# A change to a kernel

A Trainium2 kernel in raw Bass. Each change is traced through the code before it is run; then its result is given, and at the end why.

## The inputs

From the reference program:

~~~python
D_MODEL = 1024
BATCH = 1
SEQ = 256
DEPTH = 1
CHUNK = 64
MIX_WIDTH = D_MODEL
POOL_WIDTH = D_MODEL // 2
POOL_GROUPS = 4
POOL_GROUP_DIM = POOL_WIDTH // POOL_GROUPS
POOL_WINDOWS = (2, 4, 8, 16)
GDN_WIDTH = MIX_WIDTH - POOL_WIDTH
GDN_HEADS = 4
GDN_HEAD_DIM = GDN_WIDTH // GDN_HEADS
CONV_WIDTH = 4
D_FF = 4 * D_MODEL
EPS = 1e-6
IN_WIDTH = POOL_WIDTH + 4 * GDN_WIDTH + 2 * GDN_HEADS
DEPTH_2 = 2
N_MIXERS = 2
N_LAYERS_A = (DEPTH_2 + 1) // 2
N_LAYERS_B = DEPTH_2 // 2
SGU_BLOCK = 128
SGU_WIDTH = 2 * D_MODEL
SGU_GROUPS = 16
SGU_GROUP_DIM = SGU_WIDTH // SGU_GROUPS
RWKV_HEAD_DIM = 64
RWKV_HEADS = D_MODEL // RWKV_HEAD_DIM
DECAY_LORA = 64
AAA_LORA = 64
MV_LORA = 32
GATE_LORA = 128
FFN_HIDDEN = 4 * D_MODEL
RMS_EPS = 1e-6
LN_EPS = 1e-5
GN_EPS = 64e-5
_drawn_inputs = setup_inputs
def setup_inputs(seed=0):
    out = dict(first_inputs(seed))
    for name, value in second_inputs(seed + 1).items():
        if name != "x":
            out[name + "_2"] = value
    return out
def setup_inputs(seed=0):
    import zlib
    import numpy as np
    out = dict(_drawn_inputs(seed))
    spreads = {}
    factors = {'norm_mix': 2.822,
     'gdn_norm': 6.502,
     'norm_mlp': 3.088,
     'sgu_b_in_2': 4.931,
     'sgu_ln_g_2': 3.876,
     'sgu_ln_b_2': 8.0,
     'rwkv_w_lora_a_2': 8.0,
     'rwkv_w_lora_b_2': 8.0,
     'rwkv_a0_2': 5.141,
     'rwkv_ln_g_2': 5.074,
     'rwkv_ln_b_2': 8.0}
    for name, (base, spread) in spreads.items():
        noise = np.random.default_rng([zlib.crc32(name.encode()), seed]).standard_normal(out[name].shape)
        drawn = base * np.exp(spread * noise) if base else spread * noise
        out[name] = __import__('jax').numpy.asarray(drawn.astype(out[name].dtype))
    for name, factor in factors.items():
        out[name] = (out[name] * factor).astype(out[name].dtype)
    return out
~~~

## The kernel

This version passes the check below. Parts that the changes do not touch are left out, as marked.

~~~python
from contextlib import ExitStack
import concourse.bass as bass
import numpy as np
from concourse import mybir
F32 = mybir.dt.float32
F32R = mybir.dt.float32r
ALU = mybir.AluOpType
ACT = mybir.ActivationFunctionType
AX_X = mybir.AxisListType.X
P = 128
T = 256
D = 1024
KT = D // P
# ... lines 14 to 30 left out
U_SGU = U_FFN1 + 4 * FCH
U_SGO = U_SGU + 16
U_FFN2 = U_SGO + 8
U_LORA = U_FFN2 + 4 * FCH
U_RKV = U_LORA
# ... lines 36 to 50 left out
CMATS = {}
# ... lines 52 to 76 left out
        self.engine, self.semaphore, self.n = engine, semaphore, 0
    def add(self, instruction):
        instruction.then_inc(self.semaphore, 1)
        self.n += 1
        return self.n
    def settle(self, n=None):
        self.engine.wait_ge(self.semaphore, self.n if n is None else n)
# ... lines 84 to 86 left out
def build_on(ctx, nc, dram, out, last_phase):
# ... lines 88 to 92 left out
    on = {p: PHASES.index(p) <= PHASES.index(last_phase) for p in PHASES}
    n_units = {"mixer": U_FFN1, "ffn1": U_SGU, "sgu": U_FFN2, "ffn2": U_LORA, "rwkv": U_FFN3,
# ... lines 95 to 109 left out
    act_hi, act_lo = act_parts[:, 0], act_parts[:, 1]
# ... lines 111 to 119 left out
    banks = ctx.enter_context(nc.psum_tensor("banks", [P, 4096], F32))
    bank = [banks[:, 512 * b:512 * b + 512] for b in range(8)]
# ... lines 122 to 130 left out
    def vcol(name, k=0, n=1):
        a = VECS[name][0]
        return vec[:, a + k:a + k + n]
# ... lines 134 to 148 left out
    w_used = sem("unit_used")
# ... lines 150 to 162 left out
    a_hi = sem("activation_high")
# ... lines 164 to 166 left out
    sq_done = sem("squares")
    ss_done = sem("square_sums")
    r_done = sem("scales")
    x_done, x_tile = sem("residual"), sem("residual_last_but_one")
    X_MIX, X_FFN1, X_FIN, X_SGU, X_FFN2, X_RWKV, X_FFN3 = 0, 4, 8, 12, 16, 20, 24
# ... lines 172 to 188 left out
    half_copied, unit_taken, x_added = sem("half_copied"), sem("ffn_unit_taken"), sem("ffn_part_added")
    last_tile = sem("ffn_last_tile_in_psum")
    acc_ps = sem("accumulated")
    out_used = sem("output_activation_used")
    sq_folded = sem("squares_folded")
# ... lines 194 to 204 left out
    MX.sq = carve(10328, KT, T)
# ... lines 206 to 212 left out
    MX.Kd, MX.S = carve(14424, 4, P), carve(14936, 4, P)
# ... lines 214 to 235 left out
    FFN_U = [U_FFN1, U_FFN2, U_FFN3]
# ... lines 237 to 239 left out
    FB = Buffers()
    FB.r, FB.h = carve(0, 2, T), carve(512, 2, T)
    FB.sq = carve(2048, KT, T)
# ... lines 243 to 245 left out
    FB.slots = [slot_pair[:, 0], slot_pair[:, 1], slot_arena[:], slot_own[:]]
    FFN_ORDER = []
# ... lines 248 to 250 left out
    FFN_BANK = lambda m: 2 * (m % 3)
# ... lines 252 to 254 left out
    tiles_at = lambda b: banks[:, 512 * b:512 * b + 1024].rearrange("p (t n) -> p t n", t=2)[:, :, 0:T]
    FB_AT = [14336, 10248, 14336]
    FB.r2, FB.ss = [carve(o, T) for o in FB_AT], [carve(o + T, T) for o in FB_AT]
    FB.t = [[carve(o + 512 + 512 * i, 2, T) for i in range(2)] for o in FB_AT]
    SG = Buffers()
    SG.V = carve(0, CH, SGU_E)
    SG.U = carve(4096, GT, T)
    SG.sq = [carve(4096, KT, T), carve(6144, KT, T)]
    SG.ws = carve(8192, GT, P)
    SG.bv = carve(10240, SGU_E)
    SG.T = carve(12288, GT, P)
    SG.r = [carve(14336 + T * i, T) for i in range(2)]
    SG.ss = [carve(14848 + T * i, T) for i in range(2)]
    SG.g, SG.rc = sb("gating_norms", [P, KT]), sb("gating_scales", [P, CH])
    SG.y = [carve(14848 + 512 * i, 2, T) for i in range(2)]
    SG.stats = carve(15872, CH, 4, 6)
    SG.mv = carve(15920, CH, 2)
    SG.rs = carve(15924, CH, 1)
# ... lines 273 to 279 left out
    g_done, x_folded, rc_ps, u_raw = (sem(n) for n in (
        "gating_norms", "gating_squares_folded", "gating_scales_in_psum", "u_in"))
    FFN_A = [A_FFN1, A_FFN2, A_FFN3]
    FFN_X = [X_MIX, X_SGU, X_RWKV]
    FFN_XO = [X_FFN1, X_FFN2, X_FFN3]
    FFN_G = ["norm_mlp", "norm_ffn_g0", "norm_ffn_g1"]
    FFN_H = [0, 24, 40]
# ... lines 287 to 289 left out
    SQ = {"mixer": 0, "ffn1": 7, "sgu": 8, "ffn2": 10, "rwkv": 11, "ffn3": 15, "final": 16}
# ... lines 291 to 293 left out
    h_hi2, h_lo2 = (in_arena("mixer_input_" + n, o, [P, KT, T + 2], F32R) for n, o in (("high", 14368), ("low", 12296)))
    RW = Buffers()
    RW.H = carve(0, KT, T + 1)
    RW.V = carve(0, KT, T)
    RW.XS = carve(2056, KT, T)
    RW.XK = carve(10248, KT, T)
    RW.w0, RW.lb = over_hid[:, 0:D], over_hid[:, D:2 * D]
    RW.g_lb = carve(5128, D)
    RW.IP = carve(6152, KT, CH, P)
    RW.HW = carve(6152, T)
    RW.K = carve(8200, KT, T)
    RW.sq = over_act[:, 0:UNIT].rearrange("p (a b) -> p a b", b=T)
    RW.prev = [carve(4104 + T * i, T) for i in range(2)]
    RW.A = carve(10248, KT, T)
    RW.LD = carve(12296, CH, D)
    RW.R = carve(12296, KT, T)
    RW.PC = carve(14344, KT, CH, P + 1)
    RW.HG = carve(16408, T)
    RW.a = over_hid[:, :].rearrange("p (a b) -> p a b", b=T)
    RW.la_raw = arena[:, 12288:14336]
    RW.la_sc = [carve(4104 + 4096 * i, KT, 2 * P) for i in range(2)]
    RW.omm, RW.omka, RW.kk1k = carve(16664, 48), carve(16712, 8), carve(16720, 8)
    RW.pz, RW.stats, RW.mv, RW.rs = (carve(16728, 8), carve(16736, 8, 6), carve(16784, 8, 2), carve(16800, 8, 1))
    second = lambda s, h: raw[s][:, 1024 * h:1024 * h + 1024].rearrange("p (a b) -> p a b", b=P)
    small = lambda o, n: over_act[:, o:o + 8 * n].rearrange("p (a b) -> p a b", b=n)
    RW.W5, RW.X5, RW.L5 = small(0, 32), small(256, 32), small(512, 32)
    RW.W6, RW.X6, RW.L6 = small(1024, 64), small(1536, 64), small(2048, 64)
    later = lambda s, h: over_low[s][:, 1024 * h:1024 * h + 1024].rearrange("p (a b) -> p a b", b=P)
    RW.AK = [carve(14344, 8, P), later(0, 0), carve(14344, 8, P), second(3, 1)]
    RW.RK = [carve(7176, 8, P), later(1, 1), carve(7176, 8, P), second(3, 0)]
    RW.RB = [later(3, 0), later(0, 1), second(2, 0), carve(4104, 8, P)]
    RW.WTs = [small(2560, P), later(1, 0), small(2560, P), second(2, 1)]
    RW.YN = [small(3584, RN), small(3584, RN), carve(6152, 8, RN), carve(6664, 8, RN)]
    RW.RHS, RW.SA = carve(15368, 8, RN), carve(15880, 8, RN)
    RW.BON = over_act[:, 3584:4096].rearrange("p (a b) -> p a b", b=T)
    RW.tok, RW.Z = MX.qg, sb("state", [P, 2, P])
# ... lines 330 to 332 left out
    RW.DB, RW.LB, RW.WB = blocks(arena[:, 4104:5128]), blocks(arena[:, 6152:7176]), blocks(arena[:, 7176:8200])
    RW.WTB, RW.WWB = RW.DB, RW.LB
    RW.rB = RW.Z[:].rearrange("p a b -> p (a b)")
    RW.part = RW.Z[:].rearrange("p a b -> p (a b)")
    RW.KF = [RW.tok[:].rearrange("p a b -> p (a b)").rearrange("p (a b) -> p a b", b=T), carve(4104, 2, T),
             carve(4104 + 2 * T, 2, T)]
    RW.vtok = RW.XS.rearrange("p a b -> p (a b)").rearrange("p (m n) -> p m n", m=CH)
# ... lines 340 to 382 left out
    def _(sp):
# ... lines 384 to 397 left out
        def mlp(j, after_loop=lambda: None):
            up, down = ffn_v[j]
            u0 = FFN_U[j]
            if j == 2:
                sp.wait_ge(tail_ps, ps_at(3, "SA1"))
            inner(u0, up, 0)
            if j == 2:
                sp.wait_ge(tail_ps, ps_at(3, "Y"))
            inner(u0 + 1, up, 1)
            if j == 2:
                sp.wait_ge(tail_ps, ps_at(3, "Y"))
            for m in range(2, len(FFN_ORDER)):
                if m == 6 and j == 1 and on["rwkv"]:
                    load_lora_first()
                if m == len(FFN_ORDER) - 2:
                    after_loop()
                kind, *at = FFN_ORDER[m]
                if kind == "up":
                    inner(u0 + m, up, at[0])
                else:
                    q, n = at
                    inner(u0 + m, down[:, 8 * q:8 * q + 8, :], n)
        def load_sgu():
            sp.wait_ge(x_done, X_MIX + 4)
# ... lines 422 to 424 left out
        def load_lora_first():
            sp.wait_ge(x_done, X_SGU + 4)
# ... lines 427 to 478 left out
        for i, (a, b) in enumerate(OUT_TILES):
            sp.wait_ge(x_done, n_out + i + 1)
# ... lines 481 to 483 left out
    def _(pool):
        chain = Chain(pool, pool_chain)
# ... lines 486 to 497 left out
        for g in range(NPOOL):
            src = MX.pu[:, g, :]
            for d in range(g + 1):
# ... lines 501 to 504 left out
                    dst = MX.doubling[d % 2]
                    chain.add(pool.tensor_tensor(dst[:, lo:], src[:, lo:], src[:, lo - w:T + 16 - w], ALU.add))
                    src = dst
                else:
# ... lines 509 to 517 stand in the diff
                pool.wait_ge(a_hi, A_RWKV + 16 + k + 1)
                pool.wait_ge(a_lo, A_RWKV + 16 + k + 1)
                pool.tensor_scalar(RW.XS[:, k, :], RW.H[:, k, 1:T + 1], RW.omm[:, p:p + 1], None, ALU.mult)\
                    .then_inc(xs_part, 1)
            for k in range(KT):
                pool.wait_ge(xs_done, 16 + k + 1)
                pool.wait_ge(a_hi, A_RWKV + 24 + k + 1)
                pool.tensor_tensor(act_lo[:, k, :], RW.XS[:, k, :], f32(act_hi[:, k, :]), ALU.subtract)\
# ... lines 526 to 531 stand in the diff
        def high(u, i=None):
            s = u % RING
            if type(i) is int:
                u, i = u + 4 * i, None
            if i is None:
                act.wait_ge(landed[s], landed_value(u))
                if u >= RING:
                    act.wait_ge(w_used, u - RING + 1)
            else:
                act.wait_ge(landed[s], i * 16 + landed_value(u))
                act.wait_ge(w_used, i * 4 + (u - RING + 1))
            nc.scalar.activation(whi[s][:], raw[s][:], ACT.Copy).then_inc(hi_done, 1)
        def rsqrt_of_sums(dst, ps, n, eps=EPS):
            chain.add(nc.scalar.activation(dst, ps, ACT.Ln, scale=1.0 / n, bias=eps_col(eps)))
            chain.settle()
            return nc.scalar.activation(dst, dst, ACT.Exp, scale=-0.5)
# ... lines 548 to 553 left out
        for k in range(KT):
            act.wait_ge(x_in[k // 4], 16)
            nc.scalar.activation(act_hi[:, k, :], x[:, k, :], ACT.Copy, scale=vcol("norm_mix", k)).then_inc(a_hi, 1)
        def high_half(j, t):
            act.wait_ge(landed[j] if t else half_landed[j], 16)
            nc.scalar.activation(half_of(whi[j], t), half_of(raw[j], t), ACT.Copy).then_inc(hi_done if t else hi_half, 1)
        def x_squares(h):
            hs = slice(4 * h, 4 * h + 4)
            nc.scalar.activation(MX.sq[:, hs, :], x[:, hs, :], ACT.Square).then_inc(x_squared, 1)
# ... lines 563 to 570 left out
        nc.scalar.activation(wab_hi[:], MX.wab[:], ACT.Copy).then_inc(ab_col, 1)
# ... lines 572 to 581 left out
        def silu(i):
# ... lines 583 to 585 left out
            if i < 4:
                act.wait_ge(silu_done, i + 1)
                nc.scalar.activation(MX.sq[:, 2 * i:2 * i + 2, :], kq, ACT.Square).then_inc(sq_done, 1)
        def scale_of(i):
            act.wait_ge(ss_done, 2 + i)
            rsqrt_of_sums(MX.sq[:, 2 * i:2 * i + 2, :], two(bank[4 + i % 2][:]), 1.0).then_inc(r_done, 1)
        eight = lambda ap: ap.rearrange("p (a b) -> p a b", a=8)
        def take_x(n, dst, src):
            act.wait_ge(inv_x_ps, n)
            nc.scalar.activation(dst, eight(src), ACT.Copy).then_inc(inv_x, 1)
# ... lines 596 to 605 left out
        chain.add(nc.scalar.activation(s[5], s[1], ACT.Exp, scale=-1.0))
        chain.add(nc.scalar.activation(s[4][:, 0, :], vcol("a_log", 0, 4), ACT.Exp))
        chain.settle()
        chain.add(nc.scalar.activation(s[2], s[2], ACT.Exp, scale=-1.0))
# ... lines 610 to 649 left out
        for b in range(4):
            last = nc.scalar.activation(MX.WT[:, :, 32 * b:32 * b + 32],
                                        MX.E[:, :, 0:8].rearrange("p i n -> p n i"), ACT.Copy,
                                        scale=cm[:, CMATS["quads"][0] + b:CMATS["quads"][0] + b + 1])
        last.then_inc(mx_wide, 1)
        act.wait_ge(inv_d_ps, 2)
        nc.scalar.activation(MX.W6[32:64, :, 0:32], eight(bank[5][32:64, T:2 * T]), ACT.Copy).then_inc(inv_w, 1)
# ... lines 657 to 665 left out
        for m in range(CH):
            act.wait_ge(tr_ps, 2 + m)
            nc.scalar.activation(MX.Vt[:, 4 * m:4 * m + 4, :], bank[2 + m][:].rearrange("p (a b) -> p a b", a=4),
                                 ACT.Copy).then_inc(tr_done, 1)
# ... lines 670 to 674 left out
        nc.scalar.activation(MX.S[:], bank[7][:].rearrange("p (a b) -> p a b", a=4), ACT.Copy).then_inc(step_sb, 1)
        high(12)
        for g in range(NPOOL):
# ... lines 678 to 680 left out
            nc.scalar.activation(act_hi[:, g, :], two(bank[2 + g // 2][:])[:, g % 2, :], ACT.Copy,
                                 scale=vcol("pool_scale", g)).then_inc(a_hi, 1)
# ... lines 683 to 685 left out
        for h in range(2):
            act.wait_ge(step_ps, 5 + h)
            nc.scalar.activation(MX.R[:].rearrange("p (a c) b -> p a (c b)", a=4)[:, 2 * h:2 * h + 2, :],
                                 two(bank[h][:]), ACT.Square).then_inc(sq_done, 1)
        high(13)
        for h in range(2):
            act.wait_ge(ss_done, 6 + h)
            rsqrt_of_sums(MX.rko[:, 2 * h:2 * h + 2, :], two(bank[6 + h][:]), P).then_inc(r_done, 1)
        for h in range(NGDN):
            act.wait_ge(step_sb, 5 + h)
            nc.scalar.activation(act_hi[:, 4 + h, :], MX.mix[:, h, :], ACT.Copy).then_inc(a_hi, 1)
# ... lines 697 to 703 stand in the diff
                if j == 0:
                    act.wait_ge(*((out_used, k + 1) if k < KT - 1 else (w_used, u0)))
                elif j == 1:
                    if k == 0:
                        act.wait_ge(w_used, U_SGO)
                elif k in (0, 4):
                    act.wait_ge(wo_done, k // 4 + 1)
                elif k == 6:
                    act.wait_ge(w_used, u0)
                nc.scalar.activation(act_hi[:, k, :], x[:, k, :], ACT.Copy, scale=vcol(FFN_G[j], k)).then_inc(a_hi, 1)
            if j == 2:
                high(u0 + 1)
            high(u0 + 2)
            nc.scalar.activation(FB.sq[:], x[:], ACT.Square).then_inc(sq_done, 1)
            high(u0 + 3)
            def copy_half(m):
                act.wait_ge(w_used, u0 + m + 1)
                if FFN_ORDER[m][0] == "up":
                    act.wait_ge(h_sq, 16 * j + up_before(m))
                    dst = FB.r
                else:
                    d = down_before(m)
                    if d == 14:
                        act.wait_ge(x_done, FFN_XO[j] + 1)
                    elif d >= 2:
                        act.wait_ge(x_added, 12 * j + min(d - 1, 12))
                    dst = FB.t[j][d % 2]
                nc.scalar.activation(dst, halves_at(FFN_BANK(m))[:, :, 1, :], ACT.Copy).then_inc(half_copied, 1)
            def hidden_high(m):
                i = FFN_ORDER[m][1]
                act.wait_ge(h_sq, 16 * j + i + 1)
# ... lines 735 to 740 stand in the diff
                    hidden_high(m)
                if j == 1 and on["rwkv"] and m in (14, 18):
# ... lines 743 to 755 stand in the diff
                last = nc.scalar.activation(SG.sq[1][:, k, :], x[:, k, :], ACT.Square, scale=vcol("norm_final", k))
            last.then_inc(sq_done, 1)
            high(U_SGU + 3)
            act.wait_ge(ss_done, SS["sgu"] + 1)
# ... lines 760 to 762 left out
            for g in range(4):
                high(U_SGU + 4 + 2 * g)
# ... lines 765 to 768 left out
                high(U_SGU + 5 + 2 * g)
            def gated_high(q):
# ... lines 771 to 774 left out
                nc.scalar.activation(hid_hi[:, 2 * s:2 * s + 2, :], SG.y[s][:], ACT.Copy).then_inc(h_hi, 1)
            for c in range(8):
                act.wait_ge(u_raw, c + 1)
                for t in range(2):
                    nc.scalar.activation(SG.U[:, 2 * c + t, :], SG.U[:, 2 * c + t, :], ACT.Gelu,
                                         bias=vcol("b_in_u", 2 * c + t)).then_inc(u_act, 1)
                high(U_SGU + 12 + c)
# ... lines 782 to 787 left out
            log_exp()
            for q in range(1, 8):
                if q > 1:
                    gated_high(q)
# ... lines 792 to 806 stand in the diff
            def mix_part(q, k, xs):
                p = 8 * MIXES[3 + q] + k
                nc.scalar.activation(xs[:, k, :], RW.H[:, k, 1:T + 1], ACT.Copy, scale=RW.omm[:, p:p + 1])\
                    .then_inc(xs_part, 1)
            def mixed_high(q, k, xs):
# ... lines 812 to 814 left out
                elif q:
                    act.wait_ge(w_used, U_RKV + 4 * q)
                nc.scalar.activation(act_hi[:, k, :], xs[:, k, :], ACT.Copy).then_inc(a_hi, 1)
            def take_keys(c):
                act.wait_ge(w_used, U_RKV + c + 1)
                nc.scalar.activation(RW.K[:, 2 * c:2 * c + 2, :], two(bank[c % 2][:]), ACT.Copy).then_inc(k_taken, 1)
# ... lines 821 to 828 left out
            def key_scales(c):
                act.wait_ge(kn_ps, c + 1)
                ks = RW.a[:, 2 * c:2 * c + 2, :]
# ... lines 832 to 835 left out
                nc.scalar.activation(ks, ks, ACT.Exp, scale=-0.5).then_inc(kn_done, 1)
# ... lines 837 to 851 left out
            def take_values(c):
                act.wait_ge(w_used, U_RKV + 8 + c + 1)
                nc.scalar.activation(RW.V[:, 2 * c:2 * c + 2, :], two(bank[c % 2][:]), ACT.Copy).then_inc(v_taken, 1)
# ... lines 855 to 926 left out
            def take_x(q, l):
                act.wait_ge(inv_x_ps, XD + 2 * q + l + 1)
                act.wait_ge(inv_d_ps, XD + 2 * q + l - 1)
                if l == 0:
                    nc.scalar.activation(RW.X5[:], eight(bank[0][:, 0:T]), ACT.Copy).then_inc(inv_x, 1)
                else:
                    nc.scalar.activation(RW.X6[64:P, :, :], eight(bank[0][64:P, :]), ACT.Copy).then_inc(inv_x, 1)
            def take_w(q):
                act.wait_ge(inv_d_ps, XD + 2 * q + 1)
                nc.scalar.activation(RW.W6[32:64, :, 0:32], eight(bank[1][32:64, T:2 * T]), ACT.Copy).then_inc(inv_w, 1)
            def spread(dst, src, q, done):
                for b in range(4):
                    last = nc.scalar.activation(dst[:, :, 32 * b:32 * b + 32],
                                                src[:, :, 8 * q:8 * q + 8].rearrange("p i n -> p n i"), ACT.Copy,
                                                scale=cm[:, CMATS["quads"][0] + b:CMATS["quads"][0] + b + 1])
                last.then_inc(done, 1)
            def spread_w(q):
# ... lines 944 to 949 left out
                nc.scalar.activation(RW.W5[:], w, ACT.Copy).then_inc(wide_w, 1)
                for b in range(2):
                    rows = slice(32 * b, 32 * b + 32)
                    nc.scalar.activation(RW.W6[rows, :, rows], w[rows, :, :], ACT.Copy).then_inc(wide_w, 1)
# ... lines 954 to 960 left out
            def copied(p, name, dst, src):
                act.wait_ge(tail_ps, ps_at(p, name))
                nc.scalar.activation(dst, src, ACT.Copy).then_inc(tail_act, 1)
# ... lines 964 to 975 left out
            def output_high(ks):
                for k in ks:
                    act.wait_ge(out_done, k // 2 + 1)
                    nc.scalar.activation(act_hi[:, k, :], RW.R[:, k, :], ACT.Copy).then_inc(a_hi, 1)
# ... lines 980 to 985 left out
            nc.scalar.activation(RW.L6[0:64, :, :], left[0:64, :, 64:P], ACT.Copy).then_inc(l_masked, 1)
# ... lines 987 to 1018 left out
        if on["end"]:
            mlp(2)
            for c in range(3):
                act.wait_ge(x_done, X_FFN3 + c + 1)
                nc.scalar.activation(FB.sq[:, 2 * c:2 * c + 2, :], x[:, 2 * c:2 * c + 2, :], ACT.Square).then_inc(sq_done, 1)
            act.wait_ge(x_tile, 3)
            nc.scalar.activation(FB.sq[:, 6, :], x[:, 6, :], ACT.Square).then_inc(sq_done, 1)
            act.wait_ge(x_done, X_FFN3 + 4)
            nc.scalar.activation(FB.sq[:, 7, :], x[:, 7, :], ACT.Square).then_inc(sq_done, 1)
            act.wait_ge(ss_done, SS["final"] + 1)
            rsqrt_of_sums(FB.r2[2], bank[6][:, 0:T], D).then_inc(r_done, 1)
    @block.vector
    def _(dve):
        chain = Chain(dve, dve_chain)
        def low(u, i=None):
            s = u % RING
            dve.wait_ge(hi_done, u + 1 if i is None else i * 4 + (u + 1))
            nc.vector.tensor_tensor(wlo[s][:], raw[s][:], f32(whi[s][:]), ALU.subtract).then_inc(lo_done, 1)
# ... lines 1037 to 1044 left out
        nc.vector.tensor_tensor(SG.g[:], vcol("norm_final", 0, 8), vcol("norm_mix_g0", 0, 8), ALU.mult).then_inc(g_done, 1)
        for k in range(KT):
            dve.wait_ge(x_in[k // 4], 16)
            dve.wait_ge(a_hi, A_MIX + k + 1)
# ... lines 1049 to 1059 left out
        nc.vector.tensor_tensor(MX.sq[:, 0:2, :], MX.sq[:, 0:2, :], MX.sq[:, 2:4, :], ALU.add).then_inc(sq_done, 1)
# ... lines 1061 to 1252 left out
        for g in range(NPOOL):
            dve.wait_ge(a_hi, A_OUT + 2 * (g // 2) + 2)
            nc.vector.scalar_tensor_tensor(act_lo[:, g, :], two(bank[2 + g // 2][:])[:, g % 2, :], vcol("pool_scale", g),
                                           f32(act_hi[:, g, :]), ALU.mult, ALU.subtract).then_inc(a_lo, 1)
# ... lines 1257 to 1259 left out
        dve.wait_ge(sq_done, 7)
# ... lines 1261 to 1267 left out
        for h in range(NGDN):
            dve.wait_ge(a_hi, A_OUT + 4 + h + 1)
            nc.vector.tensor_tensor(act_lo[:, 4 + h, :], MX.mix[:, h, :], f32(act_hi[:, 4 + h, :]), ALU.subtract)\
                .then_inc(a_lo, 1)
        def mlp_low(j, c):
            for k in (2 * c, 2 * c + 1):
                dve.wait_ge(x_done, FFN_X[j] + c + 1)
                dve.wait_ge(a_hi, FFN_A[j] + k + 1)
                nc.vector.scalar_tensor_tensor(act_lo[:, k, :], x[:, k, :], vcol(FFN_G[j], k), f32(act_hi[:, k, :]),
                                               ALU.mult, ALU.subtract).then_inc(a_lo, 1)
        def residual(c, bk, done, count):
            dve.wait_ge(done, count + c + 1)
            xs = x[:, 2 * c:2 * c + 2, :]
            nc.vector.tensor_tensor(xs, xs, two(bank[bk][:]), ALU.add).then_inc(x_done, 1)
# ... lines 1282 to 1290 left out
        def halved(sq, dst):
            for n in (4, 2):
                chain.add(nc.vector.tensor_tensor(sq[:, 0:n, :], sq[:, 0:n, :], sq[:, n:2 * n, :], ALU.add))
                chain.settle()
            return nc.vector.tensor_tensor(dst, sq[:, 0, :], sq[:, 1, :], ALU.add)
        def gating_low(c):
            for k in (2 * c, 2 * c + 1):
                dve.wait_ge(x_done, X_FFN1 + c + 1)
                dve.wait_ge(a_hi, A_SGU + k + 1)
                nc.vector.scalar_tensor_tensor(act_lo[:, k, :], x[:, k, :], SG.g[:, k:k + 1], f32(act_hi[:, k, :]),
                                               ALU.mult, ALU.subtract).then_inc(a_lo, 1)
        def mixer_low(c):
            if c == 0:
                nc.vector.memset(f32(h_hi2[:, :, 0:1]), 0.0)
                nc.vector.memset(f32(h_lo2[:, :, 0:1]), 0.0).then_inc(h_edge, 1)
            for k in (2 * c, 2 * c + 1):
                dve.wait_ge(x_done, X_FFN2 + c + 1)
                dve.wait_ge(a_hi, A_RWKV + k + 1)
                nc.vector.scalar_tensor_tensor(h_lo2[:, k, 1:T + 1], x[:, k, :], vcol("norm_mix_g1", k),
                                               f32(h_hi2[:, k, 1:T + 1]), ALU.mult, ALU.subtract).then_inc(a_lo, 1)
        def mlp(j, after_sum=lambda c: None):
# ... lines 1312 to 1319 stand in the diff
                chain.settle()
                chain.add(nc.vector.reciprocal(FB.r2[j], FB.r2[j]))
            def add_half(m, t):
                dve.wait_ge(half_copied, 31 * j + m + 1)
                nc.vector.tensor_tensor(t, t, halves_at(FFN_BANK(m))[:, :, 0, :], ALU.add).then_inc(unit_taken, 1)
                dve.wait_ge(unit_taken, 31 * j + m + 1)
            def up_taken(m):
                add_half(m, FB.r)
                nc.vector.scalar_tensor_tensor(FB.h, FB.r, 0.0, FB.r, ALU.max, ALU.mult).then_inc(h_sq, 1)
            def hidden_low(m):
                i = FFN_ORDER[m][1]
                slot = FB.slots[i % 4]
                dve.wait_ge(h_hi, h0 + i + 1)
                nc.vector.tensor_tensor(slot[:, 1], FB.h, f32(slot[:, 0]), ALU.subtract).then_inc(h_lo, 1)
            def down_taken(m):
                q, n = FFN_ORDER[m][1:]
                t = FB.t[j][down_before(m) % 2]
                add_half(m, t)
                chain.add(nc.vector.tensor_tensor(t, t, over(FB.r2[j], 2), ALU.mult))
                if q:
                    dve.wait_ge(x_added, 12 * j + 4 * (q - 1) + n + 1)
                chain.settle()
                xs = x[:, 2 * n:2 * n + 2, :]
                nc.vector.tensor_tensor(xs, xs, t, ALU.add).then_inc(x_done if q == 3 else x_added, 1)
            for m in range(len(FFN_ORDER) - 1):
                if FFN_ORDER[m][0] == "up":
# ... lines 1346 to 1355 stand in the diff
                if j == 1 and on["rwkv"]:
                    if m in (8, 12):
                        scale_lora((m - 8) // 4)
                    elif m in (16, 20):
                        n = (m - 16) // 4
# ... lines 1361 to 1381 stand in the diff
                chain.add(nc.vector.tensor_scalar(RW.omka, vcol("k_a", 0, 8), -1.0, 1.0, ALU.mult, ALU.add))
                chain.add(nc.vector.tensor_scalar(RW.kk1k, vcol("k_k", 0, 8), 1024.0, None, ALU.mult))
                chain.settle()
                dve.wait_ge(la_in, 48)
            v = RW.la_raw.rearrange("p (k n) -> p k n", k=KT)
            for m, a, b in ((3, 0, 64), (4, 64, P), (5, P, 2 * P)):
                mu = (RW.omm[:, 8 * m:8 * m + 8], vcol("mu", 8 * m, 8))[n].rearrange("p (k n) -> p k n", n=1)
# ... lines 1389 to 1396 left out
        if on["ffn1"]:
            mlp(0, lambda c: gating_low(c) if on["sgu"] else None)
        if on["sgu"]:
            r1, r2 = SG.r
            def fold(v):
                dve.wait_ge(sq_done, SQ["sgu"] + v + 1)
                halved(SG.sq[v], SG.ss[v]).then_inc(x_folded, 1)
# ... lines 1404 to 1407 left out
            dve.wait_ge(r_done, RD["sgu"] + 1)
            dve.wait_ge(ss_done, SS["sgu"] + 2)
            chain.add(nc.vector.tensor_tensor(r2, r1, r1, ALU.mult))
            chain.settle()
            nc.vector.tensor_tensor(r2, r2, bank[7][:, 0:T], ALU.mult).then_inc(norm_done, 1)
            dve.wait_ge(r_done, RD["sgu"] + 2)
            nc.vector.tensor_tensor(r2, r2, r1, ALU.mult).then_inc(norm_done, 1)
# ... lines 1415 to 1421 left out
            def final_norm(k):
                ins = nc.vector.scalar_tensor_tensor(x[:, k, :], x[:, k, :], vcol("norm_final", k), r1, ALU.mult,
                                                     ALU.mult)
                if k % 2:
                    ins.then_inc(x_done, 1)
# ... lines 1427 to 1502 left out
            for c in range(4):
                accumulated(ACC_SGU, c, U_FFN2)
                xs = x[:, 2 * c:2 * c + 2, :]
                nc.vector.tensor_tensor(xs, xs, two(bank[2 + c][:]), ALU.add).then_inc(x_done, 1)
# ... lines 1507 to 1512 left out
        if on["rwkv"]:
            dve.wait_ge(r_done, RD["rwkv"] + 1)
# ... lines 1515 to 1521 left out
            def mixed_low(q, k, xs):
                dve.wait_ge(a_hi, A_RWKV + 8 * (q + 1) + k + 1)
# ... lines 1524 to 1526 left out
            def take_receptance(c):
                dve.wait_ge(w_used, U_RKV + 4 + c + 1)
# ... lines 1529 to 1578 left out
                nc.vector.scalar_tensor_tensor(RW.H[:, k, 1:T + 1], x[:, k, :], vcol("norm_mix_g1", k), RW.rB,
                                               ALU.mult, ALU.mult).then_inc(h_ready, 1)
# ... lines 1581 to 1708 left out
            def output_low(ks):
                for k in ks:
                    dve.wait_ge(a_hi, A_WO + k + 1)
# ... lines 1712 to 1783 left out
        if on["end"]:
# ... lines 1785 to 1790 left out
            for a, b in OUT_TILES:
                xs = x[:, a:b, :]
                nc.vector.tensor_tensor(xs, xs, over(FB.r2[2], b - a), ALU.mult).then_inc(x_done, 1)
    @block.tensor
    def _(pe):
# ... lines 1796 to 1835 left out
        def project_low_last(u, b, a0):
            s = u % RING
            h, l = (w[s][:, :].rearrange("p (k n) -> p k n", k=KT) for w in (whi, wlo))
            parts = [(k, slice(t * P, t * P + P), bank[b][:, t * T:t * T + T], t) for t in range(2) for k in range(KT)]
            pe.wait_ge(lo_done, u + 1)
            for k, cs, dst, t in parts:
                pe.wait_ge(a_hi, a0 + k + 1)
# ... lines 1843 to 1881 left out
        def input_squares():
            pe.wait_ge(const_set, 1)
            pe.wait_ge(sq_done, 1)
            sum_squares(MX.sq, 2, bank[7][:, 0:T]).then_inc(ss_done, 1)
# ... lines 1886 to 1904 left out
        def norms(i):
            pe.wait_ge(sq_done, 2 + i)
# ... lines 1907 to 2074 left out
        def mixed_out(c, ks, done=None):
# ... lines 2076 to 2089 left out
        for c in range(4):
            mixed_out(c, range(4))
            if c < 2:
                pe.wait_ge(sq_done, 6 + c)
# ... lines 2094 to 2113 left out
        def mlp(j):
            u0, h0, a0 = FFN_U[j], FFN_H[j], FFN_A[j]
            def wide(dst, l_hi, l_lo, parts, start, stop):
                nc.tensor.matmul(two(dst), l_hi, parts, start=start, stop=False, skip_group_check=True)
                return nc.tensor.matmul(dst[:, T:2 * T], l_lo, parts[:, 0, :], start=False, stop=stop,
                                        skip_group_check=True)
            def begin(m):
                q = (u0 + m) % RING
                pe.wait_ge(lo_done, u0 + m + 1)
                if m >= 3:
                    pe.wait_ge(unit_taken, 31 * j + m - 2)
                return (w[q][:, :].rearrange("p (k n) -> p k n", k=KT) for w in (whi, wlo))
            def up(m):
                h, l = begin(m)
                for t in range(2):
                    for k in range(KT):
                        if m == 0 and t == 0:
                            pe.wait_ge(a_lo, a0 + k + 1)
                        cs = slice(t * P, t * P + P)
                        ins = wide(bank[FFN_BANK(m) + t], h[:, k, cs], l[:, k, cs], act_parts[:, :, k, :],
                                   start=k == 0, stop=k == KT - 1)
# ... lines 2135 to 2151 stand in the diff
                    for k in range(KT):
                        cs, parts = slice(t * P, t * P + P), hidden_of(3, k)
                        ins = split_matmul(bank[FFN_BANK(m) + t][:, 0:T], h[:, k, cs], l[:, k, cs], parts[:, 0, :],
                                           parts[:, 1, :], start=k == 0, stop=k == KT - 1)
                    ins.then_inc(w_used if t else last_tile, 1)
            for m0 in range(0, len(FFN_ORDER), 8):
                for m in range(m0, m0 + 4):
                    up(m)
# ... lines 2160 to 2172 stand in the diff
            mlp(0)
        if on["sgu"]:
            def row_sums(q):
                if q >= 2:
                    pe.wait_ge(t_done, q - 1)
# ... lines 2178 to 2181 left out
            def square_sum(v):
                pe.wait_ge(x_folded, v + 1)
                nc.tensor.matmul(bank[6 + v][:, 0:T], ones, SG.ss[v], start=True, stop=True).then_inc(ss_done, 1)
# ... lines 2185 to 2190 left out
            for c in range(8):
# ... lines 2192 to 2194 left out
                pe.wait_ge(lo_done, u + 1)
                if g >= 2 and half == 0:
                    pe.wait_ge(v_raw, 2 * (g - 1))
                for m in range(CH):
                    ms = slice(m * P, m * P + P)
                    for j in range(4):
                        k = 4 * half + j
                        if g == 0 and m == 0:
                            pe.wait_ge(a_lo, A_SGU + k + 1)
                        ins = split_matmul(bank[2 * (g % 2) + m][:], act_hi[:, k, ms], act_lo[:, k, ms], h[:, j, :],
                                           l[:, j, :], start=k == 0, stop=k == KT - 1)
                    if c == 2 and m == 0:
                        square_sum(1)
                    if c == 3 and m == 0:
                        scales_by_token()
# ... lines 2210 to 2243 left out
        if on["ffn2"]:
            mlp(1)
        if on["rwkv"]:
            def input_sums(c):
                pe.wait_ge(sq_done, SQ["rwkv"] + c + 1)
                for k in (2 * c, 2 * c + 1):
                    ins = nc.tensor.matmul(bank[6][:, 0:T], ones, RW.sq[:, k, :], start=k == 0, stop=k == KT - 1)
                return ins
            def small_products(k):
                pe.wait_ge(a_lo, A_RWKV + k + 1)
                for b in range(2):
                    ns = slice(b * P, b * P + P)
                    split_matmul(bank[4 + b][:, 0:T], la_hi[0][:, k, ns], la_lo[0][:, k, ns], h_hi2[:, k, 1:T + 1],
                                 h_lo2[:, k, 1:T + 1], start=k == 0, stop=k == KT - 1, skip_group_check=True)
                    ins = split_matmul(bank[4 + b][:, T:2 * T], la_hi[1][:, k, ns], la_lo[1][:, k, ns], h_hi2[:, k, 0:T],
                                       h_lo2[:, k, 0:T], start=False, stop=k == KT - 1, skip_group_check=True)
# ... lines 2260 to 2270 stand in the diff
            ins.then_inc(lora_ps, 1)
            def unit(n):
                if n >= 2:
                    pe.wait_ge((k_taken, r_taken, v_taken)[(n - 2) // 4], (n - 2) % 4 + 1)
                a0 = A_RWKV + 8 * (1 + n // 4)
                if n == 8:
                    project_low_last(U_RKV + n, n % 2, a0)
                    return
                if n % 4 < 3 or n == 11:
                    project(U_RKV + n, n % 2, a0 if n % 4 == 0 else None)
                    return
                project_by_tile(U_RKV + n, n % 2, act_used)
# ... lines 2283 to 2608 left out
        if on["end"]:
            mlp(2)
            for k in range(KT):
                pe.wait_ge(sq_done, SQ["final"] + (k // 2 + 1 if k < 6 else k - 2))
# ... lines 2613 to 2655 left out
~~~

## The check

Each version is built for the chip and then run in the instruction-level simulator with its race detector on. The run must end, and the outputs must be finite and agree with the reference within bounds. A version can fail by a data race, a semaphore race, a deadlock, NaN or inf, wrong values, a read of memory that it has not written, or a refusal by the build. The simulator fills memory that was never written with NaN and refuses most reads of bytes that still belong to an earlier tile. The race detector takes semaphore waits and drains, with what follows from them, as order. Queue order serves between TensorE's matmuls and transposes, except in the row-tile case below; on another engine it does not order a compute instruction's write after an earlier compute instruction's read, whatever the distance. It also counts as data races, when nothing orders them, two engines on one PSUM bank and 32-partition quadrant, reads included; two matmuls from different row tiles of one tiling mode into one bank and quadrant; and two Pool instructions in which different Q7 cores both read or both write the same 16 partitions, the cores being counted from each operand's start partition. A wait on an engine's compute instruction covers its earlier compute instructions. Most reads of SBUF or PSUM bytes last written under another tensor's name are refused, padding included.

## Change 1, to the kernel above

~~~diff
--- before.py
+++ after.py
@@ -509,9 +509,19 @@
                     pool.tensor_tensor(MX.box[:, g, :], src[:, 16:], src[:, 16 - w:T + 16 - w], ALU.add)\
                         .then_inc(box_sum, 1)
                     pool.wait_ge(box_sum, g + 1)
+        def fold_squares(j):
+            pool.wait_ge(sq_done, SQ[("ffn1", "ffn2", "ffn3")[j]] + 1)
+            for n in (4, 2):
+                chain.add(pool.tensor_tensor(FB.sq[:, 0:n, :], FB.sq[:, 0:n, :], FB.sq[:, n:2 * n, :], ALU.add))
+                chain.settle()
+            pool.tensor_tensor(FB.ss[j], FB.sq[:, 0, :], FB.sq[:, 1, :], ALU.add).then_inc(sq_folded, 1)
+        if on["ffn1"]:
+            fold_squares(0)
         if on["sgu"]:
             pool.wait_ge(sgu_in, 48)
             pool.memset(SG.ws[64:P, :, 0:64], 0.0).then_inc(mask_done, 1)
+        if on["ffn2"]:
+            fold_squares(1)
         if on["rwkv"]:
             for k in range(KT):
                 p = 8 * MIXES[5] + k
@@ -526,6 +536,8 @@
                     .then_inc(a_lo, 1)
             pool.wait_ge(w_used, U_WO)
             pool.memset(RW.W6[0:32, :, 32:64], 0.0).then_inc(w_corner, 1)
+        if on["end"]:
+            fold_squares(2)
     @block.scalar
     def _(act):
         chain = Chain(act, act_chain)
@@ -697,7 +709,7 @@
         if on["ffn1"]:
             high(U_OUT + 4)
             high(U_OUT + 5)
-        def mlp(j):
+        def mlp(j, next_high=lambda c: None):
             u0, xd, h0 = FFN_U[j], FFN_X[j], FFN_H[j]
             for k in range(KT):
                 act.wait_ge(x_done, xd + k // 2 + 1)
@@ -735,6 +747,8 @@
                 nc.scalar.activation(FB.slots[i % 4][:, 0], FB.h, ACT.Copy).then_inc(h_hi, 1)
             for m in range(len(FFN_ORDER) - 1):
                 copy_half(m)
+                if m == len(FFN_ORDER) - 3:
+                    next_high(0)
                 if m + 4 < len(FFN_ORDER) or (m + 4 < len(FFN_ORDER) + 2 and u0 + m + 4 < n_units):
                     high(u0 + m + 4)
                 if FFN_ORDER[m][0] == "up":
@@ -743,13 +757,35 @@
                     n = (m - 14) // 4
                     act.wait_ge(la_scaled, n + 1)
                     nc.scalar.activation(la_hi[n][:], RW.la_sc[n], ACT.Copy).then_inc(la_hi_done, 1)
+                if m == len(FFN_ORDER) - 3:
+                    next_high(1)
+            next_high(2)
+            next_high(3)
+        def gating_high(c):
+            act.wait_ge(g_done, 1)
+            act.wait_ge(x_done, X_FFN1 + c + 1)
+            for k in (2 * c, 2 * c + 1):
+                nc.scalar.activation(act_hi[:, k, :], x[:, k, :], ACT.Copy, scale=SG.g[:, k:k + 1]).then_inc(a_hi, 1)
+        def mixer_high(c):
+            def parts():
+                for k in (2 * c, 2 * c + 1):
+                    nc.scalar.activation(h_hi2[:, k, 1:T + 1], x[:, k, :], ACT.Copy, scale=vcol("norm_mix_g1", k))\
+                        .then_inc(a_hi, 1)
+            if c < 3:
+                act.wait_ge(x_done, X_FFN2 + c + 1)
+                parts()
+                nc.scalar.activation(RW.sq[:, 2 * c:2 * c + 2, :], x[:, 2 * c:2 * c + 2, :], ACT.Square)\
+                    .then_inc(sq_done, 1)
+                return
+            high(U_RKV + 2)
+            act.wait_ge(x_tile, 2)
+            nc.scalar.activation(RW.sq[:, 6, :], x[:, 6, :], ACT.Square)
+            act.wait_ge(x_done, X_FFN2 + 4)
+            nc.scalar.activation(RW.sq[:, 7, :], x[:, 7, :], ACT.Square).then_inc(sq_done, 1)
+            parts()
         if on["ffn1"]:
-            mlp(0)
+            mlp(0, gating_high if on["sgu"] else lambda c: None)
         if on["sgu"]:
-            act.wait_ge(g_done, 1)
-            for k in range(KT):
-                act.wait_ge(x_done, X_FFN1 + k // 2 + 1)
-                nc.scalar.activation(act_hi[:, k, :], x[:, k, :], ACT.Copy, scale=SG.g[:, k:k + 1]).then_inc(a_hi, 1)
             nc.scalar.activation(SG.sq[0][:], x[:], ACT.Square).then_inc(sq_done, 1)
             high(U_SGU + 2)
             for k in range(KT):
@@ -792,15 +828,8 @@
                 if q <= 4 or (q <= 6 and on["ffn2"]):
                     high(U_SGO + 3 + q)
         if on["ffn2"]:
-            mlp(1)
+            mlp(1, mixer_high if on["rwkv"] else lambda c: None)
         if on["rwkv"]:
-            for c in range(4):
-                act.wait_ge(x_done, X_FFN2 + c + 1)
-                for k in (2 * c, 2 * c + 1):
-                    nc.scalar.activation(h_hi2[:, k, 1:T + 1], x[:, k, :], ACT.Copy, scale=vcol("norm_mix_g1", k))\
-                        .then_inc(a_hi, 1)
-                nc.scalar.activation(RW.sq[:, 2 * c:2 * c + 2, :], x[:, 2 * c:2 * c + 2, :], ACT.Square).then_inc(sq_done, 1)
-            high(U_RKV + 2)
             act.wait_ge(ss_done, SS["rwkv"] + 1)
             rsqrt_of_sums(RW.rB, bank[6][:, 0:T], D).then_inc(r_done, 1)
             nc.scalar.preload_act_table_set("sigmoid_and_others")
@@ -1312,8 +1341,6 @@
             u0, h0 = FFN_U[j], FFN_H[j]
             low(u0 + 2)
             low(u0 + 3)
-            dve.wait_ge(sq_done, SQ[("ffn1", "ffn2", "ffn3")[j]] + 1)
-            halved(FB.sq, FB.ss[j]).then_inc(sq_folded, 1)
             def token_scale():
                 dve.wait_ge(ss_done, SS[("ffn1", "ffn2", "ffn3")[j]] + 1)
                 chain.add(nc.vector.tensor_scalar(FB.r2[j], bank[6][:, 0:T], 1.0 / D, EPS, ALU.mult, ALU.add))
@@ -1346,10 +1373,14 @@
                     up_taken(m)
                 else:
                     down_taken(m)
-                u = u0 + m + 3
-                if m and (m + 3 < len(FFN_ORDER) or (m + 3 < len(FFN_ORDER) + 2 and u < n_units)):
-                    low(u)
-                if FFN_ORDER[m][0] == "up":
+                up_last = FFN_ORDER[m][0] == "up" and m % 8 == 3
+                if up_last:
+                    hidden_low(m)
+                if m == len(FFN_ORDER) - 3:
+                    after_sum(0)
+                if m and (m + 3 < len(FFN_ORDER) or (m + 3 == len(FFN_ORDER) and u0 + m + 3 < n_units)):
+                    low(u0 + m + 3)
+                if FFN_ORDER[m][0] == "up" and not up_last:
                     hidden_low(m)
                 if m == 3:
                     token_scale()
@@ -1361,21 +1392,33 @@
                         dve.wait_ge(la_hi_done, n + 1)
                         nc.vector.tensor_tensor(la_lo[n][:], RW.la_sc[n], f32(la_hi[n][:]), ALU.subtract)\
                             .then_inc(la_lo_done, 1)
-            for c in range(3):
-                after_sum(c)
             t, b = FB.t[j][1], FFN_BANK(len(FFN_ORDER) - 1)
-            dve.wait_ge(x_added, 12 * j + 12)
-            dve.wait_ge(x_done, FFN_XO[j] + 2)
-            for i in range(2):
-                if i:
-                    dve.wait_ge(w_used, u0 + len(FFN_ORDER))
-                else:
-                    dve.wait_ge(last_tile, j + 1)
-                chain.add(nc.vector.tensor_tensor(t[:, i, :], tiles_at(b)[:, i, :], FB.r2[j], ALU.mult))
-                chain.settle()
-                nc.vector.tensor_tensor(x[:, 6 + i, :], x[:, 6 + i, :], t[:, i, :], ALU.add)\
-                    .then_inc(x_done if i else x_tile, 1)
-            after_sum(3)
+            def last_taken():
+                dve.wait_ge(x_added, 12 * j + 12)
+                dve.wait_ge(x_done, FFN_XO[j] + 2)
+                for i in range(2):
+                    if i:
+                        dve.wait_ge(w_used, u0 + len(FFN_ORDER))
+                    else:
+                        dve.wait_ge(last_tile, j + 1)
+                    chain.add(nc.vector.tensor_tensor(t[:, i, :], tiles_at(b)[:, i, :], FB.r2[j], ALU.mult))
+                    chain.settle()
+                    nc.vector.tensor_tensor(x[:, 6 + i, :], x[:, 6 + i, :], t[:, i, :], ALU.add)\
+                        .then_inc(x_done if i else x_tile, 1)
+            u = u0 + len(FFN_ORDER) + 1
+            if j == 1 and u < n_units:
+                low(u)
+                last_taken()
+                after_sum(1)
+                after_sum(2)
+                after_sum(3)
+            else:
+                after_sum(1)
+                after_sum(2)
+                last_taken()
+                after_sum(3)
+                if u < n_units:
+                    low(u)
         def scale_lora(n):
             if n == 0:
                 chain.add(nc.vector.tensor_scalar(RW.omm, vcol("mu", 0, 48), -1.0, 1.0, ALU.mult, ALU.add))
@@ -2135,17 +2178,15 @@
                 ins.then_inc(w_used, 1)
             def hidden_of(q, k):
                 return FB.slots[k // 2][:, :, k % 2, :]
-            def down(m, ks=range(KT)):
+            def down(m, t, ks):
                 q = FFN_ORDER[m][1]
                 h, l = begin(m)
                 pe.wait_ge(h_lo, h0 + 4 * q + ks[-1] // 2 + 1)
-                for t in range(2):
-                    for k in ks:
-                        cs = slice(t * P, t * P + P)
-                        ins = wide(bank[FFN_BANK(m) + t], h[:, k, cs], l[:, k, cs], hidden_of(q, k),
-                                   start=k == 0, stop=k == KT - 1)
-                if ks[-1] == KT - 1:
-                    ins.then_inc(w_used, 1)
+                for k in ks:
+                    cs = slice(t * P, t * P + P)
+                    ins = wide(bank[FFN_BANK(m) + t], h[:, k, cs], l[:, k, cs], hidden_of(q, k), start=k == 0,
+                               stop=k == KT - 1)
+                return ins
             def down_last(m):
                 h, l = begin(m)
                 for t in range(2):
@@ -2160,13 +2201,19 @@
                 if m0 == 0:
                     pe.wait_ge(sq_folded, j + 1)
                     nc.tensor.matmul(bank[6][:, 0:T], ones, FB.ss[j], start=True, stop=True).then_inc(ss_done, 1)
-                down(m0 + 4, range(6))
-                down(m0 + 5, range(6))
-                down(m0 + 4, range(6, KT))
-                down(m0 + 5, range(6, KT))
-                down(m0 + 6)
+                down(m0 + 4, 0, range(6))
+                down(m0 + 4, 1, range(6))
+                down(m0 + 5, 0, range(6))
+                down(m0 + 4, 0, range(6, KT))
+                down(m0 + 4, 1, range(6, KT)).then_inc(w_used, 1)
+                down(m0 + 5, 1, range(6))
+                down(m0 + 5, 0, range(6, KT))
+                down(m0 + 5, 1, range(6, KT)).then_inc(w_used, 1)
+                down(m0 + 6, 0, range(KT))
+                down(m0 + 6, 1, range(KT)).then_inc(w_used, 1)
                 if m0 + 7 < len(FFN_ORDER) - 1:
-                    down(m0 + 7)
+                    down(m0 + 7, 0, range(KT))
+                    down(m0 + 7, 1, range(KT)).then_inc(w_used, 1)
                 else:
                     down_last(m0 + 7)
         if on["ffn1"]:
@@ -2260,11 +2307,11 @@
                 return ins
             input_sums(0)
             input_sums(1)
+            input_sums(2)
             pe.wait_ge(la_lo_done, 2)
             pe.wait_ge(h_edge, 1)
             pe.wait_ge(x_done, X_FFN2 + 2)
             small_products(0)
-            input_sums(2)
             input_sums(3).then_inc(ss_done, 1)
             for k in range(1, KT):
                 ins = small_products(k)
~~~

### Trace

1. Hunks in order.
- Pool: `fold_squares(j)` for j = 0, 1, 2. It touches `FB.sq`, `FB.ss[j]`, `sq_done`, `sq_folded` and Pool's chain.
- ACT `mlp`: a `next_high` callback runs at m = len-3 and after the loop.
- ACT: `gating_high` and `mixer_high` replace the loops after `mlp(0)` and `mlp(1)`. They touch `act_hi`, `h_hi2`, `RW.sq`, `a_hi`, `sq_done`, `x_tile`.
- DVE `mlp`: the fold is removed, `hidden_low` precedes `low` at m%8 == 3, `after_sum(0)` moves to m = len-3, the last `low` leaves the loop, and `last_taken` is placed by j.
- PE: `down(m, t, ks)` is split by tile and interleaved.
- PE: `input_sums(2)` moves before `small_products(0)`.

2. Sizes. `31 * j` counts one less than the unit count, so FFN_ORDER has 32 entries: ups at m%8 = 0..3, downs at 4..7. len-3 is 29. `FFN_BANK` gives m=28 banks 2,3; m=29 banks 4,5; m=30 banks 0,1; m=31 banks 2,3.

3. Does the Pool fold race? It waits `sq_done` at SQ+1: 8, 11, 16. ACT gives that value on `Square(FB.sq)`, after ACT waited `x_done` for all four chunks. The three adds are separated by `chain.settle()`, and every operand starts at partition 0, so each Q7 core keeps its own partitions. All operands are SBUF fp32, legal on Pool. `FB.sq` (2048..4096) was last written by ACT through the same carve.

4. Who used `FB.ss[j]` before? The columns are 14592..14848 for j = 0 and 2, and 10504..10760 for j = 1. These overlap `MX.Kd`, `SG.bv` and `RW.PC`. Their users on DVE and PE precede the residual's `x_done`, and ACT's own uses precede its Square. Pool inherits that order through `sq_done`.

5. The removed DVE wait on `sq_done` also kept x from being overwritten during ACT's Square. DVE first writes x in `down_taken(4)`, after `token_scale` at m = 3. That waits `ss_done`, from PE's matmul, which waits `sq_folded`, from Pool, which waited `sq_done`. `FB.h` is first written after `half_copied`, which follows the Square on ACT. The removed order is restored on both buffers.

6. Could Pool's queue position hang? `fold_squares(0)` precedes the SG.ws memset, whose DMA depends on `x_done` X_MIX+4. `fold_squares(1)` precedes the rwkv mix, which needs later `a_hi`. `fold_squares(2)` follows a memset waiting on `w_used` U_WO. Each wait is on earlier work, so there is no cycle.

7. ACT at m = 29, j = 0. `copy_half(29)` waits `w_used` u0+30, so up(27), the last reader of `act_hi`, has completed before `gating_high(0)` overwrites it. `next_high(0)` needs x_done X_FFN1+1, from `down_taken(28)`, which needs only `half_copied` 29. Then `high(u0+33)` needs `w_used` u0+30, already met. `next_high(1)` needs x_done +2 from `down_taken(29)`, fed by `copy_half(29)`, already issued. DVE between those does nothing that needs ACT's next item.

8. DVE at m = 29: `after_sum(0)` waits a_hi A_SGU+1 and +2, from `next_high(0)`. `low(u0+32)` waits hi_done u0+33, from ACT's m = 28. At m = 30, `down_taken(30)` needs `copy_half(30)`, which ACT reaches after `next_high(1)`. Then `after_sum(1)`, `(2)`, `last_taken`, `after_sum(3)`, `low(u0+33)` follow ACT's chunks 1, 2, 3. Is any cycle hidden in chunk 3? `next_high(3)` waits x_done +4 from `last_taken`, which needs PE only. No cycle; `lo_done` still counts in unit order.

9. j = 1: DVE issues `low(u0+33)` first, then `last_taken`, then `after_sum(1..3)`. hi_done u0+34 comes from ACT's m = 29. `mixer_high(3)` issues `high(U_RKV+2)`, needing w_used u0+31 and a landed unit; `last_taken` does not need that `high`. The SP lines issuing that load are left out, but raw slot u0+30 is freed by `low` at m = 27.

10. `mixer_high(3)`: `x_tile` reaches 2 exactly when x[:, 6] is written for j = 1. The Square of tile 6 has no increment, but the next Square on ACT carries `sq_done`, and a wait on it covers earlier ones. The mixer still gives four increments, 12..15, matching SQ ffn3 = 15. `parts()` runs after x_done X_FFN2+4.

11. Are the bytes of `h_hi2` (14368..16432), `h_lo2` (12296..14360) and `RW.sq` free at m = 29? FB for j = 1 occupies 10248..11784, plus 0..1024 and 2048..4096. `RW.sq` lies over `over_act`, by its name the activation tensor, whose ups finished as in step 7. `la_raw` (12288..14336) is read by DVE's `scale_lora` at m = 8 and 12; before `mixer_low(0)`, DVE's turn 29 waits for its own `unit_taken`, covering those reads. The slot addresses are left out. The old ACT code wrote `h_hi2` before any wait on unit 31, which reads all slots, so moving it one unit earlier meets no new slot reader. The edge memset writes column 0 only, apart from ACT's columns 1..T.

12. `hidden_low` first at m = 3, 11, 19, 27: it waits `h_hi`, which ACT gives after `high(u0+m+4)`. That needs w_used u0+m+1, already met by `copy_half(m)`, and raw slot u0+m, freed by `low` three turns earlier. So DVE's later `low(u0+m+3)` is not needed for it. FB.h's next overwrite follows a wait on `unit_taken`, covering the read.

13. PE downs, m0 = 0: (4,t0,0-5), (4,t1,0-5), (5,t0,0-5), (4,t0,6-7), (4,t1,6-7) inc, (5,t1,0-5), (5,t0,6-7), (5,t1,6-7) inc. Does an interleaved `start` clear another group's bits? The Trainium skill's PSUM page limits the clear to one bank's quadrants. Unit 4 has banks 2,3 and unit 5 has 4,5, one per tile, so no open group loses bits. The same page has matmuls completing in program order, so `w_used` on unit 4's last matmul covers both tiles.

14. Can unit 5's earlier start wait on itself? `begin(5)` needs unit_taken m-2 = 3, meaning units 0..2 taken, and lo_done u0+6. That low is DVE's turn m = 3, fed by `high(u0+6)` at ACT's m = 2. Neither needs unit 4. The k = 6,7 parts need h_lo of the fourth up, from DVE's m = 3. For m0 = 24 the order ends with `down_last(31)`, whose banks 2,3 wait unit_taken for m = 28. No hang.

15. `input_sums(2)` earlier: sq_done 14 needs x_done X_FFN2+3, from `down_taken(30)`, which needs nothing later from PE. Bank 6 is apart from banks 4,5 of `small_products`, and its last reader, `token_scale`, is long past. `input_sums(3)` still carries `ss_done`. `small_products(1..7)` wait a_lo from DVE after `last_taken`, which needs only PE's finished unit 31.

16. Weighing: no fault emerged. The riskiest access is ACT's early overwrite of `act_hi`/`RW.sq` at m = 29, closed by `act.wait_ge(w_used, u0 + m + 1)` in `copy_half`. Next is Pool's `FB.ss` write, closed by its `sq_done` wait. The residual doubt is the hidden SP queue and slot placement. The forecast is that the version passes.

Verdict before the run: it passes the check (chance of passing: 85 in 100).

### Result

The version failed with a data race.

~~~text
PsumBankConflict: PSUM bank conflict (core 0): PE WRITE(banks) and the earlier DVE READ(banks) both use PSUM bank 0, partitions 0-31, and nothing orders them: the earlier instruction is DVE instruction #345 and engine PE is only synchronized with DVE instructions through #344.
Prior Instruction I-2746 : DVE TensorTensor wait:S[half_copied]>=31 out=[dt.float32@sb_arena_set+14848:[[16896, 128], [1, 512]]] in=[dt.float32@sb_arena_set+14848:[[16896, 128], [1, 512]], dt.float32@banks_set:[[4096, 128], [512, 2], [1, 256]]] op=AluOpType.add  update:S[ffn_unit_taken]++1
Current Instruction I-6634 :  PE Matmult wait:S[activation_low]>=25 out=[dt.float32@banks_set:[[4096, 128], [1, 512]]] in=[dt.float32r@sb_w_high2_set:[[2048, 128], [1, 512]], dt.float32r@sb_act_parts_53_set+2048:[[4096, 128], [1, 128]]] start_tensor_calc=True stop_tensor_calc=False tile_size=(128, 128) tile_position=(0, 0) 
~~~

## Trying a fix

The message sets a PE `WRITE(banks)` of bank 0, I-6634 waiting `activation_low>=25`, against DVE #345, I-2746, which waits `half_copied>=31`. That read is `add_half(30, FB.r or t)` for j = 0: `FFN_BANK(30)` is 0, so it reads banks 0 and 1. The write opens the SGU product, g = 0, m = 0, k = 0. Its `a_lo` wait used to cover DVE's turn 30, because `after_sum(0)` ran after the loop. The change calls it at m = 29, and `low(u0 + 32)` also precedes turn 30. PE needs the 31st `unit_taken`, which also covers ACT's half copy. A wait on PE keeps the early `gating_low(0)`. From k = 2 the `a_lo` counts follow turn 30. For j = 1, `small_products` uses banks 4 and 5, read at m = 29 before `mixer_low(0)`.

~~~diff
--- before.py
+++ after.py
@@ -2243,4 +2243,6 @@
                 if g >= 2 and half == 0:
                     pe.wait_ge(v_raw, 2 * (g - 1))
+                if c == 0:
+                    pe.wait_ge(unit_taken, 31)
                 for m in range(CH):
                     ms = slice(m * P, m * P + P)
~~~

The 31st `unit_taken` is carried by the conflicting read itself, so every SGU write to banks 0 and 1 follows it. DVE's turn 30 needs only ACT's copy and PE's finished unit 30, so no cycle appears; the next `unit_taken` increments come after SGU. Banks 2 and 3 are written only after `a_lo` A_SGU + 8, behind `last_taken`. The remaining risk is a second conflict in left-out lines that this one hid. Chance of passing: 86 in 100.

The patched version passed the check.

The run confirms that this race is gone and that none surfaced behind it; nothing was run on a chip. The wait cures the fault: PE's k = 0 and 1 products can no longer start before DVE's turn-30 read, an overlap that was never safe. The early `gating_low(0)` stays. "needs only ACT's copy and PE's finished unit 30" is short: `down_taken(30)` also waits `x_added`, from DVE's own earlier turns. That `mixer_low` is j = 1's callback, and how c gives g, rest on left-out lines.

## Why change 1 failed

The deciding rule is the checker's, and also the Trainium skill's PSUM page's: two engines may not touch one bank and quadrant unordered, reads included. Before the change `after_sum(0)` stood behind the whole loop, so its `a_lo` also vouched for the last bank 0 read. `begin(31)` gives no help, since it waits only for unit 28.

A chip is exposed to harm (not run): a `start` matmul overwrites unit 30's result if it comes before the reads, and an overlap raises `PSUM_COLLISION`. Whether timing produces either is unmeasured.

The trace in hindsight. Step 8 is where it slipped. It lists `after_sum(0)` in turn 29 and `down_taken(30)` in turn 30, then asks only "Is any cycle hidden in chunk 3?". That the early `a_lo` also released PE was never examined. Step 2 had already put "m=30 banks 0,1"; joined to the bank index of the printed SGU loop, this would have shown the race before the run.

Step 7 tested the early `act_hi` write against its last reader, but not what that write lets start. Step 15 traced the earlier reader of bank 6 only. It did not ask who last read banks 4 and 5, which `small_products` writes and unit 29 used; there the printed `pe.wait_ge(x_done, X_FFN2 + 2)` gives the order. No bank check at all was made for the SGU consumer, so step 16's "no fault emerged" rested on an incomplete check.

The hang conclusions in steps 8, 9 and 14 stand, but step 14 is one turn off: lo_done u0+6 comes from `low(u0 + 5)` in DVE's turn m = 2, fed by `high(u0 + 5)` at ACT's m = 1. Step 15 is also wrong that `small_products(1..7)` all wait for an a_lo given after `last_taken`: the one for k = 1 likely comes from `after_sum(0)` in turn 29, before it. Steps 7, 8 and 15 also name too few needs: `down_taken(28)` and `last_taken` wait for `x_added` too, and for j = 0 `last_taken` stands behind `after_sum(1)` and `after_sum(2)`, which wait for ACT. These waits close no cycle.

To carry over. When an increment is moved earlier in a loop, list what its old place also vouched for. For each wait on it, on any engine, check that what runs behind the wait is still ordered, by this or another wait, after every earlier conflicting access. Here that means the reads by DVE and ACT of the bank that PE is about to write.
